# Rescheduling of the late gate projections around the decode sliding-window attention on the tensor engine

A Trainium2 kernel in raw Bass, reviewed for correctness before it was run.

## The reference

~~~python
import jax, jax.numpy as jnp
from jax import lax
import numpy as np
D_MODEL = 1024
BATCH = 1
SEQ = 256
DEPTH = 1
DEC_BATCH = 8
DEC_SEQ = 1
PAST_LEN = 2048
PAGE_SIZE = 128
BRANCH_W = D_MODEL // 2
SWA_HEAD_DIM = 64
SWA_HEADS = BRANCH_W // SWA_HEAD_DIM
SWA_KV_HEADS = 2
WINDOW = 128
SWA_BLOCK = 128
GDN_HEAD_DIM = 128
GDN_HEADS = BRANCH_W // GDN_HEAD_DIM
CONV_WIDTH = 4
GDN_CHUNK = 64
MEM_LEN = 256
MEM_HEADS = 4
MEM_HEAD_DIM = BRANCH_W // MEM_HEADS
N_BRANCH = 3
N_EXPERTS = 32
TOP_K = 4
D_FF = D_MODEL
SWIGLU_LIMIT = 7.0
SWIGLU_ALPHA = 1.702
MOE_BLOCK = 128
EPS = 1e-6
SWA_Q_W = SWA_HEADS * SWA_HEAD_DIM
SWA_KV_W = SWA_KV_HEADS * SWA_HEAD_DIM
GDN_W = GDN_HEADS * GDN_HEAD_DIM
GDN_CONV_W = 3 * GDN_W
MEM_W = MEM_HEADS * MEM_HEAD_DIM
GATE_W = N_BRANCH * D_MODEL
IN_SPLITS = (SWA_Q_W, SWA_KV_W, SWA_KV_W, GDN_W, GDN_W, GDN_W, GDN_W, GDN_HEADS, GDN_HEADS, MEM_W, GATE_W)
IN_WIDTH = sum(IN_SPLITS)
IN_OFFSETS = tuple(int(o) for o in np.cumsum(IN_SPLITS)[:-1])
kernel_name = 'hybrid_swa_gdn_mem_moe_step'
F32 = jnp.float32
def rms_norm(x, gain):
    xf = x.astype(F32)
    y = xf * lax.rsqrt(jnp.mean(xf * xf, axis=-1, keepdims=True) + EPS) * gain.astype(F32)
    return y.astype(x.dtype)
def l2_norm(x):
    xf = x.astype(F32)
    return xf * lax.rsqrt(jnp.sum(xf * xf, axis=-1, keepdims=True) + EPS)
def alibi_slopes(n):
    return jnp.asarray(2.0 ** (-8.0 * np.arange(1, n + 1) / n), F32)
def sliding_window_attention(q, k_all, v_all, pos0, sinks):
    B, L, H, Dh = q.shape
    KVH = k_all.shape[2]
    G = H // KVH
    QB = SWA_BLOCK if L % SWA_BLOCK == 0 else L
    NB = L // QB
    KS = QB + WINDOW
    idx = np.arange(NB)[:, None] * QB + np.arange(KS)[None, :]
    kb = k_all[:, idx]
    vb = v_all[:, idx]
    qb = q.reshape(B, NB, QB, KVH, G, Dh)
    q_pos = pos0 + np.arange(L).reshape(NB, QB)
    k_pos = pos0 - WINDOW + idx
    dist = q_pos[:, :, None] - k_pos[:, None, :]
    valid = (dist >= 0) & (dist <= WINDOW) & (k_pos[:, None, :] >= 0)
    slopes = alibi_slopes(H).reshape(KVH, G)
    s = jnp.einsum('bnqkgd,bnskd->bnkgqs', qb, kb).astype(F32) * (Dh ** -0.5)
    s = s - slopes[None, None, :, :, None, None] * dist.astype(np.float32)[None, :, None, None, :, :]
    s = jnp.where(valid[None, :, None, None, :, :], s, -jnp.inf)
    sink = jnp.broadcast_to(sinks.astype(F32).reshape(1, 1, KVH, G, 1, 1), s.shape[:-1] + (1,))
    p = jax.nn.softmax(jnp.concatenate([s, sink], axis=-1), axis=-1)[..., :-1]
    o = jnp.einsum('bnkgqs,bnskd->bnqkgd', p.astype(vb.dtype), vb)
    return o.reshape(B, L, H * Dh)
def causal_conv_silu(x, prev, w):
    L = x.shape[1]
    xp = jnp.concatenate([prev.astype(x.dtype), x], axis=1)
    y = xp[:, 0:L] * w[0]
    for j in range(1, CONV_WIDTH):
        y = y + xp[:, j:j + L] * w[j]
    return jax.nn.silu(y), xp[:, -(CONV_WIDTH - 1):]
def _to_chunks(a, n, c):
    b, h = a.shape[0], a.shape[2]
    a = a.reshape((b, n, c, h) + a.shape[3:])
    return jnp.swapaxes(jnp.swapaxes(a, 0, 1), 2, 3)
def gated_delta_rule(q, k, v, g, beta, s0):
    B, L, H, DK = q.shape
    DV = v.shape[-1]
    C = GDN_CHUNK
    pad = (-L) % C
    n = (L + pad) // C
    def prep(a):
        a = a.astype(F32)
        a = jnp.pad(a, [(0, 0), (0, pad)] + [(0, 0)] * (a.ndim - 2))
        return _to_chunks(a, n, C)
    qc = prep(q) * (DK ** -0.5)
    kc, vc, gc, bc = prep(k), prep(v), prep(g), prep(beta)
    gcum = jnp.cumsum(gc, axis=-1)
    incl = np.tril(np.ones((C, C), bool))
    strict = np.tril(np.ones((C, C), bool), -1)
    gdiff = gcum[..., :, None] - gcum[..., None, :]
    decay = jnp.where(incl, jnp.exp(jnp.where(incl, gdiff, 0.0)), 0.0)
    kb = kc * bc[..., None]
    a_mat = jnp.where(strict, jnp.einsum('nbhik,nbhjk->nbhij', kb, kc) * decay, 0.0)
    eye = jnp.eye(C, dtype=F32)
    t_mat = lax.linalg.triangular_solve(eye + a_mat, jnp.broadcast_to(eye, a_mat.shape),
                                        left_side=True, lower=True, unit_diagonal=True)
    u = jnp.einsum('nbhij,nbhjv->nbhiv', t_mat, vc * bc[..., None])
    w = jnp.einsum('nbhij,nbhjk->nbhik', t_mat, kb * jnp.exp(gcum)[..., None])
    intra = jnp.where(incl, jnp.einsum('nbhik,nbhjk->nbhij', qc, kc) * decay, 0.0)
    def step(s, inp):
        q_i, k_i, u_i, w_i, g_i, a_i = inp
        v_new = u_i - jnp.einsum('bhck,bhkv->bhcv', w_i, s)
        o = (jnp.einsum('bhck,bhkv->bhcv', q_i * jnp.exp(g_i)[..., None], s)
             + jnp.einsum('bhij,bhjv->bhiv', a_i, v_new))
        g_last = g_i[..., -1:]
        s = (s * jnp.exp(g_last)[..., None]
             + jnp.einsum('bhck,bhcv->bhkv', k_i * jnp.exp(g_last - g_i)[..., None], v_new))
        return s, o
    s_fin, o = lax.scan(step, s0.astype(F32), (qc, kc, u, w, gcum, intra))
    o = jnp.transpose(o, (1, 0, 3, 2, 4)).reshape(B, n * C, H, DV)[:, :L]
    return o, s_fin
def memory_kv(mem, mem_norm, w_mem_kv, k_norm_mem):
    B, M, _ = mem.shape
    kv = rms_norm(mem, mem_norm) @ w_mem_kv
    k, v = jnp.split(kv, 2, axis=-1)
    k = rms_norm(k.reshape(B, M, MEM_HEADS, MEM_HEAD_DIM), k_norm_mem)
    return k, v.reshape(B, M, MEM_HEADS, MEM_HEAD_DIM)
def memory_attention(q, mem_k, mem_v):
    s = jnp.einsum('blhd,bmhd->bhlm', q, mem_k.astype(q.dtype)).astype(F32) * (q.shape[-1] ** -0.5)
    p = jax.nn.softmax(s, axis=-1)
    o = jnp.einsum('bhlm,bmhd->blhd', p.astype(q.dtype), mem_v.astype(q.dtype))
    return o.reshape(q.shape[0], q.shape[1], -1)
def moe_ffn(x2, w_router, b_router, w_mlp1, b_mlp1, w_mlp2, b_mlp2):
    T, D = x2.shape
    logits = x2.astype(F32) @ w_router.astype(F32) + b_router.astype(F32)
    top_val, top_idx = lax.top_k(logits, TOP_K)
    gate = jax.nn.softmax(top_val, axis=-1)
    n_rows = T * TOP_K
    flat_e = top_idx.reshape(-1).astype(jnp.int32)
    flat_tok = jnp.repeat(jnp.arange(T, dtype=jnp.int32), TOP_K)
    flat_g = gate.reshape(-1)
    order = jnp.argsort(flat_e)
    se, stok, sg = flat_e[order], flat_tok[order], flat_g[order]
    counts = jax.ops.segment_sum(jnp.ones((n_rows,), jnp.int32), flat_e, num_segments=N_EXPERTS)
    starts = jnp.cumsum(counts) - counts
    padded = (counts + MOE_BLOCK - 1) // MOE_BLOCK * MOE_BLOCK
    pends = jnp.cumsum(padded)
    pstarts = pends - padded
    dest = pstarts[se] + jnp.arange(n_rows, dtype=jnp.int32) - starts[se]
    n_blocks = -(-n_rows // MOE_BLOCK) + N_EXPERTS
    n_slots = n_blocks * MOE_BLOCK
    slot_tok = jnp.zeros((n_slots,), jnp.int32).at[dest].set(stok)
    slot_gate = jnp.zeros((n_slots,), F32).at[dest].set(sg)
    block_e = jnp.minimum(jnp.searchsorted(pends, jnp.arange(n_blocks, dtype=jnp.int32) * MOE_BLOCK, side='right'),
                          N_EXPERTS - 1)
    def expert_block(args):
        tok, gb, e = args
        hmid = x2[tok] @ w_mlp1[e] + b_mlp1[e]
        glu = jnp.minimum(hmid[:, :D_FF], SWIGLU_LIMIT)
        lin = jnp.clip(hmid[:, D_FF:], -SWIGLU_LIMIT, SWIGLU_LIMIT)
        act = glu * jax.nn.sigmoid(SWIGLU_ALPHA * glu) * (lin + 1.0)
        y = act @ w_mlp2[e] + b_mlp2[e]
        return y.astype(F32) * gb[:, None]
    ys = lax.map(expert_block, (slot_tok.reshape(n_blocks, MOE_BLOCK), slot_gate.reshape(n_blocks, MOE_BLOCK), block_e))
    out = jnp.zeros((T, D), F32).at[slot_tok].add(ys.reshape(n_slots, D))
    return out.astype(x2.dtype)
def hybrid_layer(x, pos0, win_k, win_v, gdn_state, conv_state, mem_k, mem_v,
                 ln1_gain, w_in, q_norm_swa, k_norm_swa, swa_sinks, conv_w, a_log, dt_bias, gdn_norm,
                 q_norm_mem, w_branch, w_out, ln2_gain, w_router, b_router, w_mlp1, b_mlp1, w_mlp2, b_mlp2):
    B, L, D = x.shape
    h = rms_norm(x, ln1_gain)
    proj = h @ w_in
    (q_s, k_s, v_s, q_g, k_g, v_g, z_g, a_g, b_g, q_m, gate_logits) = jnp.split(proj, IN_OFFSETS, axis=-1)
    q_s = rms_norm(q_s.reshape(B, L, SWA_HEADS, SWA_HEAD_DIM), q_norm_swa)
    k_s = rms_norm(k_s.reshape(B, L, SWA_KV_HEADS, SWA_HEAD_DIM), k_norm_swa)
    v_s = v_s.reshape(B, L, SWA_KV_HEADS, SWA_HEAD_DIM)
    k_all = jnp.concatenate([win_k.astype(k_s.dtype), k_s], axis=1)
    v_all = jnp.concatenate([win_v.astype(v_s.dtype), v_s], axis=1)
    o_swa = sliding_window_attention(q_s, k_all, v_all, pos0, swa_sinks)
    new_win_k, new_win_v = k_all[:, -WINDOW:], v_all[:, -WINDOW:]
    qkv, new_conv = causal_conv_silu(jnp.concatenate([q_g, k_g, v_g], axis=-1), conv_state, conv_w)
    qg, kg, vg = jnp.split(qkv, [GDN_W, 2 * GDN_W], axis=-1)
    qg = l2_norm(qg.reshape(B, L, GDN_HEADS, GDN_HEAD_DIM))
    kg = l2_norm(kg.reshape(B, L, GDN_HEADS, GDN_HEAD_DIM))
    vg = vg.reshape(B, L, GDN_HEADS, GDN_HEAD_DIM)
    beta = jax.nn.sigmoid(b_g.astype(F32))
    g = -jnp.exp(a_log.astype(F32)) * jax.nn.softplus(a_g.astype(F32) + dt_bias.astype(F32))
    o_g, new_s = gated_delta_rule(qg, kg, vg, g, beta, gdn_state)
    o_g = rms_norm(o_g.astype(x.dtype), gdn_norm) * jax.nn.silu(z_g.reshape(B, L, GDN_HEADS, GDN_HEAD_DIM))
    q_m = rms_norm(q_m.reshape(B, L, MEM_HEADS, MEM_HEAD_DIM), q_norm_mem)
    o_m = memory_attention(q_m, mem_k, mem_v)
    branches = jnp.stack([o_swa, o_g.reshape(B, L, GDN_W), o_m], axis=2)
    gates = jax.nn.sigmoid(gate_logits.reshape(B, L, N_BRANCH, D))
    mixed = jnp.einsum('blnc,ncd->blnd', branches, w_branch)
    x = x + jnp.sum(gates * mixed, axis=2) @ w_out
    h2 = rms_norm(x, ln2_gain)
    x = x + moe_ffn(h2.reshape(B * L, D), w_router, b_router, w_mlp1, b_mlp1, w_mlp2, b_mlp2).reshape(B, L, D)
    return x, new_win_k, new_win_v, new_s.astype(gdn_state.dtype), new_conv
def setup_inputs(seed: int = 0) -> dict:
    key = jax.random.key(seed)
    ks = iter(jax.random.split(key, 40))
    def nrm(shape, scale):
        return scale * jax.random.normal(next(ks), shape, F32)
    def gain(shape):
        return 1.0 + nrm(shape, 0.02)
    a_log = jnp.log(jax.random.uniform(next(ks), (DEPTH, GDN_HEADS), F32, 1.0, 16.0))
    dt = jnp.exp(jax.random.uniform(next(ks), (DEPTH, GDN_HEADS), F32, float(np.log(1e-3)), float(np.log(1e-1))))
    dt_bias = dt + jnp.log(-jnp.expm1(-dt))
    return {
        'x_prompt': nrm((BATCH, SEQ, D_MODEL), 1.0),
        'x_sample': nrm((DEC_BATCH, DEC_SEQ, D_MODEL), 1.0),
        'cache_swa_k': nrm((DEPTH, DEC_BATCH, WINDOW, SWA_KV_HEADS, SWA_HEAD_DIM), 1.0),
        'cache_swa_v': nrm((DEPTH, DEC_BATCH, WINDOW, SWA_KV_HEADS, SWA_HEAD_DIM), 1.0),
        'state_gdn': nrm((DEPTH, DEC_BATCH, GDN_HEADS, GDN_HEAD_DIM, GDN_HEAD_DIM), 0.1),
        'state_conv': nrm((DEPTH, DEC_BATCH, CONV_WIDTH - 1, GDN_CONV_W), 1.0),
        'cache_mem_k': nrm((DEPTH, DEC_BATCH, MEM_LEN, MEM_HEADS, MEM_HEAD_DIM), 1.0),
        'cache_mem_v': nrm((DEPTH, DEC_BATCH, MEM_LEN, MEM_HEADS, MEM_HEAD_DIM), 1.0),
        'mem_prompt': nrm((BATCH, MEM_LEN, D_MODEL), 1.0),
        'ln1_gain': gain((DEPTH, D_MODEL)),
        'w_in': nrm((DEPTH, D_MODEL, IN_WIDTH), D_MODEL ** -0.5),
        'q_norm_swa': gain((DEPTH, SWA_HEAD_DIM)),
        'k_norm_swa': gain((DEPTH, SWA_HEAD_DIM)),
        'swa_sinks': nrm((DEPTH, SWA_HEADS), 0.5),
        'conv_w': nrm((DEPTH, CONV_WIDTH, GDN_CONV_W), CONV_WIDTH ** -0.5),
        'a_log': a_log,
        'dt_bias': dt_bias,
        'gdn_norm': gain((DEPTH, GDN_HEAD_DIM)),
        'q_norm_mem': gain((DEPTH, MEM_HEAD_DIM)),
        'k_norm_mem': gain((DEPTH, MEM_HEAD_DIM)),
        'mem_norm': gain((DEPTH, D_MODEL)),
        'w_mem_kv': nrm((DEPTH, D_MODEL, 2 * MEM_W), D_MODEL ** -0.5),
        'w_branch': nrm((DEPTH, N_BRANCH, BRANCH_W, D_MODEL), BRANCH_W ** -0.5),
        'w_out': nrm((DEPTH, D_MODEL, D_MODEL), D_MODEL ** -0.5),
        'ln2_gain': gain((DEPTH, D_MODEL)),
        'w_router': nrm((DEPTH, D_MODEL, N_EXPERTS), D_MODEL ** -0.5),
        'b_router': nrm((DEPTH, N_EXPERTS), 0.01),
        'w_mlp1': nrm((DEPTH, N_EXPERTS, D_MODEL, 2 * D_FF), D_MODEL ** -0.5),
        'b_mlp1': nrm((DEPTH, N_EXPERTS, 2 * D_FF), 0.01),
        'w_mlp2': nrm((DEPTH, N_EXPERTS, D_FF, D_MODEL), D_FF ** -0.5),
        'b_mlp2': nrm((DEPTH, N_EXPERTS, D_MODEL), 0.01),
    }
def reference(x_prompt, x_sample, cache_swa_k, cache_swa_v, state_gdn, state_conv, cache_mem_k, cache_mem_v,
              mem_prompt, ln1_gain, w_in, q_norm_swa, k_norm_swa, swa_sinks, conv_w, a_log, dt_bias, gdn_norm,
              q_norm_mem, k_norm_mem, mem_norm, w_mem_kv, w_branch, w_out, ln2_gain, w_router, b_router,
              w_mlp1, b_mlp1, w_mlp2, b_mlp2):
    xp, xs = x_prompt, x_sample
    Bp = xp.shape[0]
    swa_kp, swa_vp, swa_ks, swa_vs = [], [], [], []
    gdn_p, gdn_s, conv_p, conv_s, mem_kp, mem_vp = [], [], [], [], [], []
    for l in range(DEPTH):
        lw = (ln1_gain[l], w_in[l], q_norm_swa[l], k_norm_swa[l], swa_sinks[l], conv_w[l], a_log[l], dt_bias[l],
              gdn_norm[l], q_norm_mem[l], w_branch[l], w_out[l], ln2_gain[l], w_router[l], b_router[l],
              w_mlp1[l], b_mlp1[l], w_mlp2[l], b_mlp2[l])
        mk, mv = memory_kv(mem_prompt, mem_norm[l], w_mem_kv[l], k_norm_mem[l])
        zero_win = jnp.zeros((Bp, WINDOW, SWA_KV_HEADS, SWA_HEAD_DIM), xp.dtype)
        zero_s = jnp.zeros((Bp, GDN_HEADS, GDN_HEAD_DIM, GDN_HEAD_DIM), xp.dtype)
        zero_conv = jnp.zeros((Bp, CONV_WIDTH - 1, GDN_CONV_W), xp.dtype)
        xp, pk, pv, ps, pc = hybrid_layer(xp, 0, zero_win, zero_win, zero_s, zero_conv, mk, mv, *lw)
        xs, sk, sv, ss, sc = hybrid_layer(xs, PAST_LEN, cache_swa_k[l], cache_swa_v[l], state_gdn[l], state_conv[l],
                                          cache_mem_k[l], cache_mem_v[l], *lw)
        swa_kp.append(pk); swa_vp.append(pv); swa_ks.append(sk); swa_vs.append(sv)
        gdn_p.append(ps); gdn_s.append(ss); conv_p.append(pc); conv_s.append(sc)
        mem_kp.append(mk); mem_vp.append(mv)
    return (xp, xs,
            jnp.stack(swa_kp), jnp.stack(swa_vp), jnp.stack(swa_ks), jnp.stack(swa_vs),
            jnp.stack(gdn_p), jnp.stack(gdn_s), jnp.stack(conv_p), jnp.stack(conv_s),
            jnp.stack(mem_kp), jnp.stack(mem_vp))
_drawn_inputs = setup_inputs
def setup_inputs(seed=0):
    import zlib
    import numpy as np
    out = dict(_drawn_inputs(seed))
    spreads = {}
    factors = {'q_norm_swa': 17.095,
     'k_norm_swa': 2.918,
     'q_norm_mem': 8.0,
     'k_norm_mem': 2.913,
     'mem_norm': 2.931,
     'b_mlp1': 8.0,
     'b_mlp2': 23.529,
     'swa_sinks': 52.443,
     'gdn_norm': 16.294,
     'b_router': 3.923,
     'ln2_gain': 3.119}
    for name, (base, spread) in spreads.items():
        noise = np.random.default_rng([zlib.crc32(name.encode()), seed]).standard_normal(out[name].shape)
        drawn = base * np.exp(spread * noise) if base else spread * noise
        out[name] = __import__('jax').numpy.asarray(drawn.astype(out[name].dtype))
    for name, factor in factors.items():
        out[name] = (out[name] * factor).astype(out[name].dtype)
    return out
~~~

## The kernel before

This version passed the check below.

Parts that the change does not touch are left out, as marked.

~~~python
from contextlib import ExitStack
import concourse.bass as bass
from concourse import mybir
F32 = mybir.dt.float32
BF16 = mybir.dt.bfloat16
I32 = mybir.dt.int32
U32 = mybir.dt.uint32
ALU = mybir.AluOpType
ACT = mybir.ActivationFunctionType
AX = mybir.AxisListType.X
P = 128
D = 1024
KD = D // P
NP_TOK = 256
NB = 8
T = NP_TOK + NB
EPS = 1e-6
NEG = -1e30
HD_S, H_S, KV_S, WIN = 64, 8, 2, 128
HD_G, H_G = 128, 4
HD_M, H_M, MEM = 128, 4, 256
N_EXP, TOP_K = 32, 4
LIMIT, ALPHA = 7.0, 1.702
SLOTS, SLOT = 12, 2048
PRE_SLOTS = 8
BLK = 64
EXTRA = 16
N_ITEM = N_EXP + EXTRA + 2
N_BLK = -(-T // BLK)
CONV_FLAT = 3 + NP_TOK + 4 * NB
OFF_Z, OFF_AB, OFF_QM, OFF_GATE = 2304, 2816, 2824, 3336
BRANCHES = (0, 1, 2)
TOK = [(0, P), (P, P), (2 * P, NB)]
INVERSE = [
# ... lines 35 to 56 left out
INV_COPIES = sum(step[3][0] == "copy" for step in INVERSE)
# ... lines 58 to 62 left out
CHAINS = {
# ... lines 64 to 93 left out
PRIMED = ("put", "y_evac")
# ... lines 95 to 97 left out
def build_program(nc, ctx, A, O):
    sems, signalled = {}, {}
    where = {name: (chain, i) for chain, steps in CHAINS.items() for i, (name, _) in enumerate(steps)}
    def handle(name):
        if name not in sems:
            sems[name] = ctx.enter_context(nc.semaphore(name))
# ... lines 104 to 123 left out
    ring = ctx.enter_context(nc.sbuf_tensor("ring", [P, SLOTS, SLOT], F32))
    ARENA = 28632
    arena = ctx.enter_context(nc.sbuf_tensor("arena", [P, ARENA], F32))
# ... lines 127 to 164 left out
    G = grid(G_flat, T)
# ... lines 166 to 188 left out
    B = [ctx.enter_context(nc.psum_tensor(f"bank{i}", [P, 512], F32)) for i in range(8)]
# ... lines 190 to 194 left out
    PC_MKV = len(pieces)
    pieces += [columns(w_mkv, 256 * i) for i in range(4)]
    PC_IN = len(pieces)
    pieces += [columns(w_in, 256 * i) for i in range(OFF_Z // 256)]
    N_PROJ = len(pieces)
    PC_LATE = {}
# ... lines 201 to 205 left out
    PC_SWA = len(pieces)
# ... lines 207 to 209 left out
    PC_STATE = len(pieces)
# ... lines 211 to 213 left out
    PC_BR = {}
# ... lines 215 to 220 left out
    PC_MK = len(pieces)
    pieces += [[(0, SLOT, 512, mk[:, 4 * i:4 * i + 4, :])] for i in range(4)]
    pieces += branch_pieces(BRANCHES[1])
    PC_MV = len(pieces)
    pieces += [[(0, SLOT, 512, mv[:, 4 * i:4 * i + 4, :])] for i in range(4)]
    pieces += branch_pieces(BRANCHES[2])
    PC_OUT = len(pieces)
    pieces += [columns(w_out, 256 * i) for i in range(4)]
    N_PRE = len(pieces)
    SPARE_FREE = [("gdn_stored", 1), ("gdn_stored", 1), ("ms_q", 1)]
# ... lines 231 to 248 left out
    N_SPARE = len(SPARE_FREE)
# ... lines 250 to 267 left out
    OB = [(B[5], B[6], B[7]), (B[0], B[1], B[2])]
    LATE_BANKS = [2, 3, 0, 1, 3, 4, 5] + [6 + n % 2 for n in range(7, 17)] + [1 + (n + 1) % 2 for n in range(17, 23)] + [7, 3, 3, 3, 3]
    n_store = [0]
    HN = [4, 5, 8, 4]
    HN_BASE = [0, 4, 9, 17]
# ... lines 273 to 307 left out
    OUTER_BANKS = [4, 5, 6, 7, 0, 1, 2, 4]
# ... lines 309 to 524 left out
    def _(pe):
        def mm(out, lhsT, rhs, start=True, stop=True):
            return nc.tensor.matmul(out, lhsT, rhs, start=start, stop=stop, skip_group_check=True)
        def tr(out, in_):
            n = in_.shape[0]
            return nc.tensor.transpose(out, in_, ident[0:n, 0:n])
        def stay_awake(bank, n, width=512):
            for _ in range(n):
                mm(bank[:, 0:width], ones, xT_flat[:, 0:width])
# ... lines 534 to 538 left out
            if g == 8:
                pe.wait_ge(*at("mem_landed", 16))
            if g >= 4:
                if g - 4 >= 8:
                    pe.wait_ge(*at("tr_evac_dve", 4 + g - 11))
                else:
                    pe.wait_ge(*at("tr_evac_dve" if g % 2 else "tr_evac_act", (g - 4) // 2 + 1))
            src = x_nat if g < 8 else mem_nat
            for c in range(2):
                ins = tr(B[g % 4][:, P * c:P * c + P], src[:, c, P * k:P * k + P])
            if g < 8:
                ins = tr(B[g % 4][:, 2 * P:T], xs_nat[0:NB, P * k:P * k + P])
            ins.then_inc(sem("x_T"), 1)
        def layer_sums(i, n, squares):
            pe.wait_ge(*at("ln_sq", i + 1))
            for k in range(KD):
                ins = mm(B[4 + i][:, 0:n], ones, squares[:, n * k:n * k + n], start=(k == 0), stop=(k == KD - 1))
            ins.then_inc(sem("ln_ss"), 1)
        layer_sums(0, T, G_flat)
        pe.wait_ge(*at("prm_landed", 160))
        tr(B[7][:, 0:76], prm[0:76, :]).then_inc(sem("prm_T"), 1)
        pe.wait_ge(*at("cst_landed", 16))
        for c in range(12):
            ins = tr(B[6][:, 24 * c:24 * c + 24], cst_nat[0:24, P * c:P * c + P])
        ins.then_inc(sem("cst_T"), 1)
        layer_sums(1, NP_TOK, cv_flat)
        def project(i, half, n, rhs):
            if half == 0:
                has_landed(pe, i)
            if n >= 4:
                pe.wait_ge(*at("proj_evac", n - 3))
            w = grid(slot(i), 256)
            for k in range(KD):
                if n == 0:
                    pe.wait_ge(*at("hT_ready", k + 1))
                ins = mm(B[n % 4][:, 0:T], w[:, k, P * half:P * half + P], rhs[:, k, :], start=(k == 0), stop=(k == KD - 1))
            ins.then_inc(sem("proj"), 1)
        def late(n, after=None, blocks=range(KD)):
            if blocks[0] == 0:
                has_landed(pe, PC_LATE[n // 2])
                if after is not None:
                    pe.wait_ge(*at("late_out", after + 1))
            w = grid(slot(PC_LATE[n // 2]), 256)
            a = P * (n % 2)
            for k in blocks:
                ins = mm(B[LATE_BANKS[n]][:, 0:T], w[:, k, a:a + P], hT[:, k, :], start=(k == 0), stop=(k == KD - 1))
            if blocks[-1] == KD - 1:
                ins.then_inc(sem("late_ps"), 1)
        def branch(j, chunks=range(8)):
            for d in chunks:
                i = PC_BR[BRANCHES[j]] + d // 4
                has_landed(pe, i)
                w = grid(slot(i), 512)
                m = 8 * j + d
                if m >= 4:
                    pe.wait_ge(*at("merged", m - 3))
                for c in range(4):
                    ins = mm(B[4 + m % 4][:, 0:T], w[:, c, P * (d % 4):P * (d % 4) + P], oT[:, 4 * BRANCHES[j] + c, :],
                             start=(c == 0), stop=(c == 3))
                ins.then_inc(sem("branch"), 1)
        def norm_sums(s, lhsT, squares=G_flat):
            pe.wait_ge(*at("hn_sq", s + 1))
            for i in range(HN[s]):
                if i >= 4 or s:
                    pe.wait_ge(*at("hn_rt", max(HN_BASE[s], HN_BASE[s] + i - 3) if i >= 4 else HN_BASE[s]))
                mm(B[4 + i % 4][:, 0:T], lhsT, squares[:, T * i:T * i + T]).then_inc(sem("hn_ss"), 1)
        for n in range(4):
            project(n // 2, n % 2, n, hT)
        pe.wait_ge(*at("memTn_ready", 8))
        for n in range(4, 12):
            i, c = n // 2, n % 2
            has_landed(pe, i)
            pe.wait_ge(*at("proj_evac", n - 3))
            w = grid(slot(i), 256)
            for k in range(KD):
                ins = mm(B[n % 4][:, 0:256], memTn[:, k, P * c:P * c + P], w[:, k, :], start=(k == 0), stop=(k == KD - 1))
            ins.then_inc(sem("proj"), 1)
        pe.wait_ge(*at("const_ready", 3))
        pe.wait_ge(*at("cst_done", 1))
        pe.wait_ge(*at("colp_ready", 1))
        norm_sums(0, ones)
        for n in range(12, 30):
            project(PC_IN + (n - 12) // 2, n % 2, n, hT)
        pe.wait_ge(*at("wab_landed", 16))
        pe.wait_ge(*at("hn_rt", 4))
        for k in range(KD):
            ins = mm(B[4][0:8, 0:T], w_ab[:, k, :], hT[:, k, :], start=(k == 0), stop=(k == KD - 1))
        ins.then_inc(sem("ab_ps"), 1)
        pe.wait_ge(*at("proj_evac", 28))
        late(0)
        late(1)
        pe.wait_ge(*at("ab_T", 1))
        for c, (a, n) in enumerate(TOK):
            ins = tr(B[5][0:n, 8 * c:8 * c + 8], ab_T[0:8, a:a + n])
        ins.then_inc(sem("ab_nT"), 1)
        pe.wait_ge(*at("ab_done", 1))
        norm_sums(1, blk64)
        pe.wait_ge(*at("proj_evac", 30))
        late(2)
        late(3)
        norm_sums(2, ones)
        pe.wait_ge(*at("memkv_ready", 1))
        pe.wait_ge(*at("hn_rt", HN_BASE[3]))
        for c in range(2):
            for h in range(H_M):
                ins = tr(B[6 + c][:, P * h:P * h + P], Kn[:, c, P * h:P * h + P])
            ins.then_inc(sem("kmT_ps"), 1)
        pe.wait_ge(*at("conv_saved", 1))
        pe.wait_ge(*at("late_out", 4))
        cs = grid(conv_save, 27)
        for c in range(12):
            ins = tr(B[c // 4][0:27, P * (c % 4):P * (c % 4) + P], cs[:, c, :])
            if c % 4 == 3:
                ins.then_inc(sem("conv_rows_ps"), 1)
        late(4)
        late(5)
        late(6)
        def attend(tag, n, between, scores, values, part_n):
            if tag == "mm":
                pe.wait_ge(*at("late_out", 7))
            for i in range(n):
                if i >= 2:
                    pe.wait_ge(*at(tag + "_s_evac", i - 1))
                scores(i, B[i % 2]).then_inc(sem(tag + "_s"), 1)
            for i in between:
                late(i, after=i - 2 if i > between[1] else None)
            for i in range(n):
                pe.wait_ge(*at(tag + "_p", 1))
                if i >= 2:
                    pe.wait_ge(*at(tag + "_pT", i - 1))
                part_n(i, B[2 + i % 2]).then_inc(sem(tag + "_pT_ps"), 1)
                if i:
                    values(i - 1)
            values(n - 1)
        pe.wait_ge(*at("hn_done", HN_BASE[3]))
        pe.wait_ge(*at("KmT_ready", 2))
        pe.wait_ge(*at("conv_rows_ready", 3))
        def mm_scores(i, bank):
            h, q = i // 2, i % 2
            return mm(bank[:, 0:256], qm[:, h, P * q:P * q + P], KmT[:, h, :])
        def mm_turn(i, bank):
            tr(bank[:, 0:P], mm_s[:, i, 0:P])
            return tr(bank[:, P:2 * P], mm_s[:, i, P:2 * P])
        def mm_values(i):
            h, q = i // 2, i % 2
            pe.wait_ge(*at("mm_pT", i + 1))
            if q == 0 and h >= 2:
                pe.wait_ge(*at("mm_o", h - 1))
            for c in range(2):
                ins = mm(B[4 + h % 2][:, P * q:P * q + P], Vm[:, c, P * h:P * h + P], mm_pT[:, i % 2, P * c:P * c + P],
                         start=(c == 0), stop=(c == 1))
            ins.then_inc(sem("mm_o_ps"), 1)
        attend("mm", 8, (7, 8, 9), mm_scores, mm_values, mm_turn)
        stay_awake(B[3], 1, T)
        pe.wait_ge(*at("late_out", 10))
        pe.wait_ge(*at("mm_o", 4))
        for j in range(2):
            tr(B[6][:, P * j:P * j + P], vsT[:, P * j:P * j + P])
        tr(B[6][:, 2 * P:3 * P], qsk[:, 4, P:2 * P]).then_inc(sem("swa_nat"), 1)
        tr(B[7][0:NB, 0:P], qsk[:, 4, 2 * P:T])
        tr(B[7][0:NB, P:2 * P], vsT[:, 2 * P:T]).then_inc(sem("swa_nat"), 1)
        stay_awake(B[3], 2, T)
        pe.wait_ge(*at("k_dup", 1))
        pe.wait_ge(*at("swa_rows_ready", 2))
        def sw_scores(i, bank):
            r = HD_S * (i % 2)
            q, k = qsk[r:r + HD_S, i // 2, :], k_dup[r:r + HD_S, i // 4, :]
            mm(bank[:, 0:P], q[:, 0:P], k[:, 0:P])
            return mm(bank[:, P:3 * P], q[:, P:2 * P], k[:, 0:2 * P])
        def sw_turn(i, bank):
            for c in range(3):
                ins = tr(bank[:, P * c:P * c + P], sw_s3[:, i, P * c:P * c + P])
            return ins
        def sw_values(i):
            r, v = HD_S * (i % 2), HD_S * (i // 4)
            pe.wait_ge(*at("sw_pT", i + 1))
            if i % 2 == 0 and i >= 4:
                pe.wait_ge(*at("sw_o", i // 2 - 1))
            out = B[4 + (i // 2) % 2][r:r + HD_S, :]
            mm(out[:, 0:P], kv_nat[:, v:v + HD_S], sw_pT[:, i % 2, 0:P])
            mm(out[:, P:2 * P], kv_nat[:, v:v + HD_S], sw_pT[:, i % 2, P:2 * P], stop=False)
            mm(out[:, P:2 * P], kv_nat[:, P + v:P + v + HD_S], sw_pT[:, i % 2, 2 * P:3 * P],
               start=False).then_inc(sem("sw_o_ps"), 1)
        attend("sw", 8, (10, 11, 12, 13, 14), sw_scores, sw_values, sw_turn)
        stay_awake(B[3], 1, T)
        pe.wait_ge(*at("sw_o", 4))
        has_landed(pe, PC_SWA)
        kc, vc = grid(slot(PC_SWA)[:, 0:1024], P), grid(slot(PC_SWA)[:, 1024:2048], P)
        for b in range(NB):
            ins = tr(B[b // 4][:, P * (b % 4):P * (b % 4) + P], kc[:, b, :])
            if b % 4 == 3:
                ins.then_inc(sem("ss_kT_ps"), 1)
        stay_awake(B[3], 3, T)
        pe.wait_ge(*at("ss_q", 1))
        mm(B[3][0:64, 0:1], ss_prod, ones[:, 0:1])
        mm(B[3][0:64, 1:2], rows64[0:1, 0:64], ones[0:1, 0:1])
        mm(B[3][0:64, 2:3], rows64[0:1, 64:128], ones[0:1, 0:1]).then_inc(sem("ss_new"), 1)
        for b in range(NB):
            pe.wait_ge(*at("ss_kT", b // 4 + 1))
            ins = mm(B[2][:, 8 * b:8 * b + 8], sw_kT[:, b, :], q_bd[:, 8 * b:8 * b + 8])
        ins.then_inc(sem("ss_s"), 1)
        pe.wait_ge(*at("ss_sT", 1))
        tr(B[4][0:64, 0:P], ss_T).then_inc(sem("ss_rows"), 1)
        late(15, after=13)
        pe.wait_ge(*at("ss_p", 1))
        mm(B[3][:, 0:64], ss_pb[0:64, :], ident[0:64, 0:64])
        tr(B[5][:, 0:64], ss[0:64, 0:P]).then_inc(sem("ss_pT_ps"), 1)
        pe.wait_ge(*at("ss_pT", 1))
        for b in range(NB):
            ins = mm(B[2][:, 8 * b:8 * b + 8], vc[:, b, :], ss_pT[:, 8 * b:8 * b + 8])
        ins.then_inc(sem("ss_o_ps"), 1)
        late(16, after=14)
        pe.wait_ge(*at("ss_done", 1))
        pe.wait_ge(*at("decay_ready", 1))
        for c in range(2):
            mm(B[0][:, 4 * c:4 * c + 4], tri_incl, g_n[:, c, :])
            ins = mm(B[0][:, 8 + 4 * c:12 + 4 * c], ones, g_n[:, c, :])
        ins.then_inc(sem("gd_cum"), 1)
        for c in range(2):
            for h in range(H_G):
                ins = mm(B[1 + c][:, P * h:P * h + P], g_n[:, c, h:h + 1].broadcast_to([P, P]), tri_incl)
            ins.then_inc(sem("gd_row"), 1)
        for c in range(2):
            for h in range(H_G):
                ins = mm(B[3 + c][:, P * h:P * h + P], beta_n[:, c, h:h + 1].broadcast_to([P, P]), ident)
            ins.then_inc(sem("gd_brow"), 1)
        pe.wait_ge(*at("late_out", 17))
        for c in range(2):
            for h in range(H_G):
                k = cv[:, 4 + h, P * c:P * c + P]
                ins = mm(B[5 + c][:, P * h:P * h + P], k, k)
            ins.then_inc(sem("gd_kk"), 1)
        for c in range(2):
            if c:
                pe.wait_ge(*at("gd_cum_evac", 1))
                stay_awake(B[0], 2, T)
            for h in range(H_G):
                ins = mm(B[7 if c == 0 else 0][:, P * h:P * h + P], cv[:, 4 + h, P * c:P * c + P], cv[:, h, P * c:P * c + P])
            ins.then_inc(sem("gd_qk"), 1)
        pe.wait_ge(*at("gd_dec", 2))
        for c in range(2):
            if c:
                stay_awake(B[2], 3, T)
            for h in range(H_G):
                ins = tr(B[1 + c][:, P * h:P * h + P], cv[:, 4 + h, P * c:P * c + P])
            ins.then_inc(sem("gd_kn"), 1)
        pe.wait_ge(*at("gd_at", 2))
        for c in range(2):
            for h in range(H_G):
                ins = tr(B[3 + c][:, P * h:P * h + P], cv[:, 8 + h, P * c:P * c + P])
            ins.then_inc(sem("gd_vn"), 1)
        pe.wait_ge(*at("gd_qk_done", 2))
        for s, (kind, a, b, _) in enumerate(INVERSE):
            for c in range(2):
                if s:
                    pe.wait_ge(*at(*inverse_out(s - 1, c)))
                bank = B[(5, 6, 7, 0)[2 * (s % 2) + c]]
                for h in range(H_G):
                    m = 4 * c + h
                    out = bank[:, P * h:P * h + P]
                    ins = tr(out, inv[a][:, m, :]) if kind == "turn" else mm(out, inv[a][:, m, :], inv[b][:, m, :])
                ins.then_inc(sem("inv_ps"), 1)
            if s == 0:
                pe.wait_ge(*at("gd_kdec", 2))
                late(17)
            else:
                n, q = 18 + (s - 1) // 4, (s - 1) % 4
                late(n, after=n - 2 if n > 18 else None, blocks=range(2 * q, 2 * q + 2))
        for c in range(2):
            pe.wait_ge(*at(*inverse_out(len(INVERSE) - 1, c)))
        pe.wait_ge(*at("gd_vbeta", 2))
        def per_head(bank, left, right, name, **kw):
            for h in range(H_G):
                ins = mm(bank[:, P * h:P * h + P], left(h), right(h), **kw)
            if name:
                ins.then_inc(sem(name), 1)
        pe.wait_ge(*at("late_out", 23))
        T_inv = inv[3]
        per_head(B[1], lambda h: T_inv[:, h, :], lambda h: v_beta[:, h, :], "gd_v0")
        late(23, blocks=range(0, 2))
        pe.wait_ge(*at("gd_v0_evac", 1))
        per_head(B[2], lambda h: k_dec[:, h, :], lambda h: v_new[:, h, :], "gd_s1")
        per_head(B[3], lambda h: v_new[:, h, :], lambda h: intra[:, h, :], "gd_o0")
        late(23, blocks=range(2, 4))
        pe.wait_ge(*at("gd_s1_evac", 1))
        per_head(B[4], lambda h: cv[:, 4 + h, P:2 * P], lambda h: s_one[:, h, :], "gd_ks")
        late(23, blocks=range(4, 6))
        pe.wait_ge(*at("gd_r", 1))
        per_head(B[1], lambda h: T_inv[:, 4 + h, :], lambda h: r_new[:, h, :], "gd_v1")
        late(23, blocks=range(6, 8))
        pe.wait_ge(*at("gd_v1_evac", 1))
        for h in range(H_G):
            mm(B[5][:, P * h:P * h + P], s_one[:, h, :], q_dec[:, h, :], stop=False)
            ins = mm(B[5][:, P * h:P * h + P], v_new[:, h, :], intra[:, 4 + h, :], start=False)
        ins.then_inc(sem("gd_o1"), 1)
        per_head(B[2], lambda h: k_dec[:, 4 + h, :], lambda h: v_new[:, h, :], "gd_s2")
        stay_awake(B[0], 3, T)
        pe.wait_ge(*at("gdn_state_ready", 1))
        pe.wait_ge(*at("gs_kq", 1))
        for i in range(32):
            if i % 16 == 0:
                has_landed(pe, PC_STATE + i // 16)
            g, j = i % 4, i // 4
            ins = mm(B[j // 4][32 * g:32 * g + 32, P * (j % 4):P * (j % 4) + P], gs[:, 2 * i:2 * i + 32],
                     slot(PC_STATE + i // 16)[:, P * (i % 16):P * (i % 16) + P])
        ins.then_inc(sem("gs_ps"), 1)
        mm(B[2][:, 0:32], ones, gs_qk)
        mm(B[2][:, 32:96], ones[0:8, :], gs_dg[0:8, :]).then_inc(sem("gs_sums"), 1)
        late(24)
        pe.wait_ge(*at("gs_half_dve", 1))
        pe.wait_ge(*at("gs_half_act", 1))
        for j in range(8):
            ins = tr(B[5 + j // 4][:, P * (j % 4):P * (j % 4) + P], gs_by_row[:, P * j:P * j + P])
        ins.then_inc(sem("gs_back"), 1)
        late(25, after=24)
        pe.wait_ge(*at("gs_v", 1))
        tr(B[2][:, 0:P], vn_copies)
        tr(B[2][:, P:2 * P], k_copies).then_inc(sem("gs_rows"), 1)
        late(26, after=25)
        pe.wait_ge(*at("late_out", 24))
        for j in range(8):
            t, g = j // 4, j % 4
            if g == 0:
                pe.wait_ge(*at("gs_mask", t + 1))
            if j == 7:
                late(27, after=26, blocks=range(0, 4))
                pe.wait_ge(*at("gs_state_ready", 1))
            mm(B[OUTER_BANKS[j]][:, :], gs_nat[32 * g:32 * g + 32, P:2 * P],
               vn_mask[t][32 * g:32 * g + 32, :, :].rearrange("p a b -> p (a b)")).then_inc(sem("gs_outer"), 1)
        late(27, after=26, blocks=range(4, 8))
        pe.wait_ge(*at("gs_state_ready", 8))
        for h in range(H_M):
            ins = tr(B[0][0:NB, P * h:P * h + P], qm[:, h, 2 * P:T])
        ins.then_inc(sem("ms_q_ps"), 1)
        norm_sums(3, ones, sq3)
        pe.wait_ge(*at("hn_rt", 21))
        pe.wait_ge(*at("ms_q", 1))
        for b in range(NB):
            if b >= 2:
                pe.wait_ge(*at("ms_mul", b - 1))
            mm(B[1 + b % 2][:, :], pick8[0:8, b, :], q_nat8[0:8, :]).then_inc(sem("ms_qb"), 1)
            branch(0, [b])
        pe.wait_ge(*at("o_ready", 1))
        branch(1, [0, 1])
        pe.wait_ge(*at("late_out", 28))
        pe.wait_ge(*at("ms_s", 8))
        for c in range(2):
            ins = tr(B[0][0:32, P * c:P * c + P], ms_T[:, 32 * c:32 * c + 32])
        ins.then_inc(sem("ms_rows"), 1)
        branch(1, [2, 3])
        pe.wait_ge(*at("ms_p", 1))
        for c in range(2):
            ins = tr(B[1][:, 32 * c:32 * c + 32], ms[0:32, P * c:P * c + P])
        ins.then_inc(sem("ms_pT_ps"), 1)
        branch(1, [4])
        pe.wait_ge(*at("ms_pT", 1))
        for b in range(NB):
            i = PC_MV + b // 2
            has_landed(pe, i)
            v = grid(slot(i), 512)
            for c in range(2):
                ins = mm(B[2 + b // 4][32 * (b % 4):32 * (b % 4) + 32, :], ms_pT[:, 32 * c:32 * c + 32],
                         v[:, 2 * (b % 2) + c, :], start=(c == 0), stop=(c == 1))
            ins.then_inc(sem("ms_o_ps"), 1)
        branch(1, [5])
        for j in range(2):
            pe.wait_ge(*at("ms_o_evac", j + 1))
            for h in range(H_M):
                ins = tr(B[j][:, P * h:P * h + P], ms_pv[:, j, P * h:P * h + P])
            ins.then_inc(sem("ms_oT"), 1)
        branch(1, [6, 7])
        pe.wait_ge(*at("ms_done", 1))
        branch(2)
        def router_round(i):
            pe.wait_ge(*at("x1", 4 * i + 4))
            for k in range(4 * i, 4 * i + 4):
                g = 32 * (k % 4)
                ins = mm(B[5][g:g + 32, 0:T], w_rt[:, k, :], xT[:, k, :], start=(i == 0), stop=(i == 1))
            ins.then_inc(sem("lg_ps"), 1)
        def square_round(i):
            pe.wait_ge(*at("ln_sq", 4 * i + 6))
            for k in range(4 * i, 4 * i + 4):
                g = 32 * (k % 4)
                ins = mm(B[6][g:g + 32, 0:T], ones[:, 0:32], G[:, k, :], start=(i == 0), stop=(i == 1))
            ins.then_inc(sem("sq_ps"), 1)
        def rows_of_h2(c, j):
            a, n = TOK[c]
            pe.wait_ge(*at("gain_x", 4 * j + 4))
            for k in range(4):
                ins = tr(B[H2_BANKS[c][j]][0:n, P * k:P * k + P], hT[:, 4 * j + k, a:a + n])
            ins.then_inc(sem("h2_nat_ps"), 1)
        pe.wait_ge(*at("merged", 24))
        for d in range(8):
            i = PC_OUT + d // 2
            has_landed(pe, i)
            w = grid(slot(i), 256)
            if d >= 4:
                pe.wait_ge(*at("x1", d - 3))
            for k in range(KD):
                ins = mm(B[d % 4][:, 0:T], w[:, k, P * (d % 2):P * (d % 2) + P], mT[:, k, :], start=(k == 0), stop=(k == KD - 1))
            ins.then_inc(sem("out_ps"), 1)
            if d == 4:
                pe.wait_ge(*at("b_landed", 16))
                for f in range(16):
                    ins = tr(B[7][:, 32 * f:32 * f + 32], b1_nat[0:32, P * f:P * f + P])
                ins.then_inc(sem("b1_ps"), 1)
        pe.wait_ge(*at("wrt_ready", 1))
        router_round(0)
        pe.wait_ge(*at("x1", 8))
        router_round(1)
        square_round(0)
        square_round(1)
# ... lines 951 to 962 left out
        rows_of_h2(2, 1)
        stay_awake(B[5], 2)
        pe.wait_ge(*at("sel", 1))
        for c, (a, n) in enumerate(TOK):
# ... lines 967 to 969 left out
        ins.then_inc(sem("rank"), 1)
        stay_awake(B[4], 2)
        def gather_rows(u):
            pe.wait_ge(*at("pick_0", u + 1))
# ... lines 974 to 995 left out
        H, TB, YB, SB = B[0:2], B[2:4], B[4], B[5:8]
# ... lines 997 to 1425 left out
    def _(dve):
# ... lines 1427 to 1833 left out
        E_STEPS = 12
# ... lines 1835 to 1920 left out
_INS = ['x_prompt', 'x_sample', 'cache_swa_k', 'cache_swa_v', 'state_gdn', 'state_conv', 'cache_mem_k', 'cache_mem_v',
# ... lines 1922 to 1924 left out
_OUTS = [('y_p', (1, 256, 1024)), ('y_s', (8, 1, 1024)), ('swa_kp', (1, 1, 128, 2, 64)), ('swa_vp', (1, 1, 128, 2, 64)),
# ... lines 1926 to 1928 left out
def kernel(**inputs):
# ... lines 1930 to 1935 left out
    for name in _INS:
        a = _np.ascontiguousarray(inputs[name])
        arrays[f"in_{name}"] = a
        A[name] = nc.dram_tensor(f"in_{name}", a.shape, _mybir.dt.from_np(a.dtype), kind="ExternalInput").ap()
    for name, shape in _OUTS:
        O[name] = nc.dram_tensor(f"out_{name}", shape, _mybir.dt.float32, kind="ExternalOutput").ap()
# ... lines 1942 to 1945 left out
~~~

## The change

The decode sliding-window section is a chain of small matmuls separated by waits on the other engines. The change fills those waits with work that is already available: projection 15 is issued one K-block at a time between the eight score matmuls, and projection 16 moves up to cover the softmax wait. Three filler matmuls take over the place that projection 16 had, so that the tensor engine stays busy until `ss_done`. The arithmetic is meant to be unchanged.

~~~diff
--- before.py
+++ after.py
@@ -735,20 +735,23 @@
         mm(B[3][0:64, 2:3], rows64[0:1, 64:128], ones[0:1, 0:1]).then_inc(sem("ss_new"), 1)
         for b in range(NB):
             pe.wait_ge(*at("ss_kT", b // 4 + 1))
             ins = mm(B[2][:, 8 * b:8 * b + 8], sw_kT[:, b, :], q_bd[:, 8 * b:8 * b + 8])
+            if b < 7:
+                late(15, after=13, blocks=[b])
         ins.then_inc(sem("ss_s"), 1)
+        late(15, after=13, blocks=[7])
         pe.wait_ge(*at("ss_sT", 1))
         tr(B[4][0:64, 0:P], ss_T).then_inc(sem("ss_rows"), 1)
-        late(15, after=13)
+        late(16, after=14)
         pe.wait_ge(*at("ss_p", 1))
         mm(B[3][:, 0:64], ss_pb[0:64, :], ident[0:64, 0:64])
         tr(B[5][:, 0:64], ss[0:64, 0:P]).then_inc(sem("ss_pT_ps"), 1)
         pe.wait_ge(*at("ss_pT", 1))
         for b in range(NB):
             ins = mm(B[2][:, 8 * b:8 * b + 8], vc[:, b, :], ss_pT[:, 8 * b:8 * b + 8])
         ins.then_inc(sem("ss_o_ps"), 1)
-        late(16, after=14)
+        stay_awake(B[3], 3, T)
         pe.wait_ge(*at("ss_done", 1))
         pe.wait_ge(*at("decay_ready", 1))
         for c in range(2):
             mm(B[0][:, 4 * c:4 * c + 4], tri_incl, g_n[:, c, :])
~~~

## The check

The check is the build for the chip, then a run in the instruction-level simulator with its race detector on. The run must end, and the outputs must be finite and agree with the reference within bounds. The ways it can end:

A. it passes
B. a data race: two accesses to the same memory (SBUF, PSUM or DRAM) that nothing orders, a PSUM bank conflict among them
C. a semaphore race: a wait that different increments can meet, or an increment or clear that is not ordered with a wait and can change what the wait sees
D. deadlock or hang: instructions wait on each other for ever, whether the build finds the cycle, the simulator stops, or the run times out
E. NaN or inf turns up in an output or on the way
F. wrong values: finite, but they differ from the reference by more than the check allows
G. a read of memory that was never written or still holds another tile's data, or an access out of bounds
H. the build refuses the kernel: no space, an operand or instruction that the hardware rules do not allow, or a check of the builder such as low-precision accumulation
I. the chip stops the program with an error

## The review, before the run

**Bank 3 around the new filler (least trusted).** The section writes `mm(B[3][:, 0:64], ss_pb[0:64, :], ident[0:64, 0:64])` and then `tr(B[5][:, 0:64], ...)`. One increment, `ss_pT_ps`, covers both. The two results have different uses.

- B[5] holds the transposed probabilities. Its copy to SBUF becomes `ss_pT`, which PE waits for before the value matmuls.
- B[3][:, 0:64] is the new token's probability replicated over 128 partitions, one column per (batch, head). It has to be multiplied by the new V row and added to the cached part in `B[2]`.

The B[3] result has to be consumed by some instruction before `ss_done`. The only wait between the B[3] write and the new `stay_awake(B[3], 3, T)` is `pe.wait_ge(*at("ss_pT", 1))`. That wait proves the B[5] copy finished. It proves nothing about B[3] unless the reader of B[3] comes before the `ss_pT` increment on the same engine, or that engine had waited for the reader before the increment.

The natural order is the reverse. The copy that unblocks PE goes first, or runs on the other engine, and the B[3] multiply runs while PE does the eight value matmuls. `stay_awake` writes `bank[:, 0:264]` with start=True, so it overlaps columns 0:64 on all partitions. It is issued before `pe.wait_ge(*at("ss_done", 1))`.

Before the change, the work at this place was late(16) in bank 6. The next write to bank 3 was `gd_brow`, behind `ss_done`. The guard on bank 3 has therefore been lost. Even with disjoint columns, a PE write against a VectorE or ScalarE read in one bank and quadrant is a collision under the Trainium skill's PSUM page. The consumer code is not shown, so a read placed before the `ss_pT` signal would rescue it.

**Other uses of bank 3.** The filler before `ss_q` precedes the `ss_new` writes, and `sw_pT` 8 has been waited for. The `ss_new` columns 0:3 are read before `ss_p`. Safe.

**Split of late(15).** Blocks [0] to [6] are issued for b = 0..6 and [7] after the loop, so each K-block is issued once. `start` falls on k=0 and `stop` on k=7, with one `late_ps` increment. The wait on `late_out` 14 and `has_landed` run only at block 0. `late` has its own local `ins`, so `ss_s` still attaches to the b=7 score matmul. Safe.

**Banks 6 and 7.** LATE_BANKS[15] = 7, last used by late(13), and `after=13` waits for `late_out` 14. LATE_BANKS[16] = 6, last used by late(14), and `after=14` waits for `late_out` 15. Scores use bank 2, rows bank 4 and probabilities bank 5. Interleaving open groups in banks 2 and 7 is harmless because the clear at a group's start covers one bank. `gd_kk` and `gd_qk` take banks 5, 6, 7 and 0 after `late_out` 17. Safe.

**Counts.** `late_ps` still rises once per projection and in order, to 28. It interleaves with many other PE signals, so it cannot sit inside an ordered chain with the ss names. Safe.

**Deadlock.** PE now needs `late_out` 14 before `ss_s`, and `late_out` 15 before `ss_pT_ps`. It hangs if an evacuating engine placed evacuation 13 behind `ss_s`, or 14 behind `ss_pT_ps`. The old order permitted both placements. Both projections are issued back in the prefill attention, so early evacuation is more likely.

**Ring slots.** PC_LATE[7] already served late(14). PC_LATE[8] is probably next to PC_SWA in load order, so its slot would have been freed by a much older piece. A slot or buffer release that relied on `late_ps` 17 implying the value matmuls would now fire early; this is unlikely.

**Operands and numerics.** `hT`, `ones` and `xT_flat` are stable here, and the sums keep their order.

A 0.17, B 0.68, C 0.01, D 0.08, E 0.01, F 0.03, G 0.01, H 0.01, I 0.00

Forecast: B

## The result

The version failed with a data race.

~~~text
PsumBankConflict: PSUM bank conflict (core 0): PE WRITE(bank3) and the earlier DVE READ(bank3) both use PSUM bank 3, partitions 0-31, and nothing orders them: the earlier instruction is DVE instruction #262 and engine PE is only synchronized with DVE instructions through #261. Two engines may not access one 2048-byte PSUM bank within the same 32-partition quadrant at the same time, reads included and whether or not their bytes overlap (here partitions 0-127 on DVE and 0-127 on PE): the bank is one single-ported RAM per partition and the hardware does not arbitrate. On trn2 the NEFF runs to completion and NRT reports TRAINIUM_NC_ERROR_TYPE_PSUM_COLLISION (NRT_EXEC_COMPLETED_WITH_ERR, code 1004), a colliding read can return corrupted data and a colliding Activation or DVE write is mostly dropped; measured for every pairing of a PE write, an Activation read or write and a DVE read or write in one block, clean across quadrants and across banks. Order the two with a semaphore wait, or put them on different banks. (neuron-cc's scheduler fences such pairs, in a pass concourse does not run; Tile serializes the accesses to each PSUM bank.)
Prior Instruction I-4103 : DVE TensorTensor out=[dt.float32@arena_set+23784:[[28632, 128], [1, 64]]] in=[dt.float32@bank3_set:[[512, 128], [1, 64]], dt.float32@arena_set+8544:[[28632, 128], [1, 8], [0, 8]]] op=AluOpType.mult  update:S[dve_step]++1
Current Instruction I-1413 :  PE Matmult out=[dt.float32@bank3_set:[[512, 128], [1, 264]]] in=[dt.float32@arena_set+2744:[[28632, 128], [1, 264]], dt.float32@arena_set+128:[[28632, 128], [1, 128]]] start_tensor_calc=True stop_tensor_calc=True tile_size=(128, 128) tile_position=(0, 0) 
~~~

## The repair

A later version passed the same check. Against the failing version:

~~~diff
--- before.py
+++ after.py
@@ -744,19 +744,19 @@
         tr(B[4][0:64, 0:P], ss_T).then_inc(sem("ss_rows"), 1)
         late(16, after=14)
         pe.wait_ge(*at("ss_p", 1))
         mm(B[3][:, 0:64], ss_pb[0:64, :], ident[0:64, 0:64])
         tr(B[5][:, 0:64], ss[0:64, 0:P]).then_inc(sem("ss_pT_ps"), 1)
         pe.wait_ge(*at("ss_pT", 1))
         for b in range(NB):
             ins = mm(B[2][:, 8 * b:8 * b + 8], vc[:, b, :], ss_pT[:, 8 * b:8 * b + 8])
         ins.then_inc(sem("ss_o_ps"), 1)
-        stay_awake(B[3], 3, T)
+        stay_awake(B[1], 3, T)
         pe.wait_ge(*at("ss_done", 1))
         pe.wait_ge(*at("decay_ready", 1))
         for c in range(2):
             mm(B[0][:, 4 * c:4 * c + 4], tri_incl, g_n[:, c, :])
             ins = mm(B[0][:, 8 + 4 * c:12 + 4 * c], ones, g_n[:, c, :])
         ins.then_inc(sem("gd_cum"), 1)
         for c in range(2):
             for h in range(H_G):
                 ins = mm(B[1 + c][:, P * h:P * h + P], g_n[:, c, h:h + 1].broadcast_to([P, P]), tri_incl)
~~~

## Why

**The fault.** Bank 3 is written again while VectorE may still be reading it. The lines, in PE order:

- `mm(B[3][:, 0:64], ss_pb[0:64, :], ident[0:64, 0:64])` writes 64 columns of bank 3.
- `tr(B[5][:, 0:64], ss[0:64, 0:P]).then_inc(sem("ss_pT_ps"), 1)` reports both results with one increment.
- `pe.wait_ge(*at("ss_pT", 1))` is the only wait PE makes between that and the filler. It holds the eight value matmuls back until `ss_pT` exists.
- `stay_awake(B[3], 3, T)` is the new line. It writes columns 0:264 of bank 3, on all 128 partitions.
- `pe.wait_ge(*at("ss_done", 1))` comes only after it.

**How the message comes about.** The earlier access is a DVE multiply. It reads 64 columns of bank 3 and multiplies them by eight values per partition, each repeated eight times (`[[28632, 128], [1, 8], [0, 8]]`). Of the printed matmuls into bank 3, only the `ss_pb` matmul writes exactly those 64 columns. The shape fits eight decode sequences times eight heads.

The later access is a PE matmul with a 264-column output in bank 3. That is `T`, the width the filler passes. The printed code has other width-`T` fillers on bank 3, but they stand before the `ss_pb` matmul and were in the version that passed.

The tool says PE is synchronized with DVE only through #261, and the read is #262. So the waits PE had made reached the instruction just in front of the read. This fits #261 being the one that signals `ss_pT`, though the DVE code for that is not printed. PE may therefore issue its eight value matmuls and start the filler before #262 has finished.

The filler also covers columns 0:64 and starts a fresh group. It is thus a write over data that may still be unread, as well as a conflict over the bank.

**Why the old version was safe.** In this place stood `late(16, after=14)`, which writes bank 6, since LATE_BANKS[16] = 6 + 16 % 2 = 6. The next write to bank 3 was the `gd_brow` group, behind the `ss_done` wait.

**The repair.** One line changes: `stay_awake(B[3], 3, T)` becomes `stay_awake(B[1], 3, T)`. Bank 1 last held the transposed cached keys of sequences 4 to 7 (`B[b // 4]` for b = 4..7). Their evacuation is covered by `pe.wait_ge(*at("ss_kT", b // 4 + 1))`, which reaches 2 at b = 4, well before the filler. No printed line between there and the filler writes bank 1. The next use is the `gd_row` group at c = 0, on the same engine and behind `ss_done`.

This cures the fault: the filler no longer touches the bank that DVE reads, and its new bank has no pending reader. It does not merely hide the access from the checker. Putting the filler on bank 3 behind the `ss_done` wait should also be safe, but the filler would then no longer fill that wait; not run.

**Lines that have nothing to do with it.** The split of late(15) over the score loop, its last block after the loop, and the earlier late(16) all stay in the repaired version, which passes.

**Not settled.** The evidence does not show which instruction #261 is, which of the three filler matmuls was reported, or whether the values would have come out wrong in that run.

## On a chip

Yes, it could do harm: the Trainium skill's PSUM page says that a PE write and a VectorE read in the same bank and quadrant at the same time raise a collision error (status 1004), and that the reader mostly gets wrong data; the tool message names the same error and says that a colliding read can return corrupted data. From the code, even without an exact overlap in time, a filler that lands first replaces columns 0:64, so the multiply would read filler sums in place of the probabilities. Whether a given run collides depends on timing, and no chip run is shown.

## The review in hindsight

The review was right. The deciding step was to treat the two results under `ss_pT_ps` separately and ask which wait covers the reader of B[3]. It noted that `pe.wait_ge(*at("ss_pT", 1))` "proves the B[5] copy finished" and "proves nothing about B[3]" unless the reader comes first on the same engine or had been waited for by that engine, and that the filler is issued before the `ss_done` wait.

It also worked out that a multiply by the new V row had to read B[3], and guessed that the copy which unblocks PE goes first or runs on the other engine. The tool's numbers agree with that guess: PE is synchronized through #261 and the read is #262. Its clearance of the late(15) split and of banks 6 and 7 is borne out by the repaired version, which keeps those lines and passes.

## What to carry to other kernels

A filler matmul whose result nobody reads is still a PSUM write, so it needs a bank whose last reader PE has already waited for. When one increment reports two results in two banks, the wait on the consumer of one need not cover the consumer of the other; trace each bank to its own reader. When a swap replaces work in one bank with work in another, look for the wait that used to stand before the next write to the new bank. Disjoint columns would not help, because on trn2 the conflict is per bank and 32-partition quadrant.
